# A change to a kernel

A Trainium2 kernel in raw Bass. Each change is traced through the code before it is run; then its result is given, and at the end why.

## The inputs

From the reference program:

~~~python
D_MODEL = 1024
BATCH = 1
SEQ = 256
DEPTH = 2
N_A = DEPTH // 2
N_B = DEPTH - N_A
CONV_W = 3
N_HEADS = 8
HEAD_DIM = D_MODEL // N_HEADS
BLOCK = 256
TOPK = 3
Q_CHUNK = 32
ROT_DIM = HEAD_DIM // 4
ROPE_THETA = 500000.0
MEM_LEN = 256
MEM_HEADS = 4
MEM_HEAD_DIM = D_MODEL // MEM_HEADS
D_FF = ((8 * D_MODEL + 3 * 256 - 1) // (3 * 256)) * 256
EPS = 1e-6
DEPTH_2 = 1
DN_HEADS = 8
DN_HEAD_DIM = 128
DN_WIDTH = DN_HEADS * DN_HEAD_DIM
CONV_K = 5
CHUNK = 64
MLA_HEADS = 8
Q_LORA = 512
KV_LORA = 256
NOPE_DIM = 128
ROPE_DIM = 64
V_DIM = 128
QK_DIM = NOPE_DIM + ROPE_DIM
MLA_WIDTH = MLA_HEADS * V_DIM
ROPE_THETA_2 = 10000.0
Q_BLOCK = 128
N_EXPERTS = 16
CAPACITY_FACTOR = 2
D_EXPERT = 1024
N_BRANCHES = 2
N_MOD = 6
IN_SPLITS = (3 * DN_WIDTH,
             DN_WIDTH,
             2 * DN_HEADS,
             2 * DN_HEADS,
             Q_LORA,
             KV_LORA,
             ROPE_DIM,
             N_BRANCHES * D_MODEL)
N_IN = sum(IN_SPLITS)
def setup_inputs(seed=0):
    out = dict(first_inputs(seed))
    for name, value in second_inputs(seed + 1).items():
        if name != "x":
            out[name + "_2"] = value
    return out
def setup_inputs(seed=0):
    import zlib
    import numpy as np
    out = dict(_drawn_inputs(seed))
    spreads = {}
    factors = {'norm_mem': 8.0,
     'norm_memkv': 8.0,
     'norm_ffn': 3.278,
     'norm_final': 2.714,
     'kv_norm': 8.0,
     'b_mod_2': 4.165,
     'g_mix_2': 5.612,
     'a_log_2': 2.745,
     'dn_o_gain_2': 8.0,
     'q_gain_2': 8.0,
     'w_uq_2': 3.131,
     'kv_gain_2': 8.0,
     'g_ffn_2': 5.005}
    for name, (base, spread) in spreads.items():
        noise = np.random.default_rng([zlib.crc32(name.encode()), seed]).standard_normal(out[name].shape)
        drawn = base * np.exp(spread * noise) if base else spread * noise
        out[name] = __import__('jax').numpy.asarray(drawn.astype(out[name].dtype))
    for name, factor in factors.items():
        out[name] = (out[name] * factor).astype(out[name].dtype)
    return out
~~~

## The kernel

This version passes the check below. Parts that the changes do not touch are left out, as marked.

~~~python
import math
import concourse.bass as bass
import numpy as np
from concourse import mybir
ALU = mybir.AluOpType
ACT = mybir.ActivationFunctionType
F32 = mybir.dt.float32
F32R = mybir.dt.float32r
I32 = mybir.dt.int32
AX_X = mybir.AxisListType.X
P = 128
EPS = 1e-6
RING = 4
LANDED = 2 * 16
AHEAD = 2
CHUNK_W = 2048
BANK = 512
SEQ = 256
D = 1024
KT = D // P
# ... lines 21 to 23 left out
ROT = 32
# ... lines 25 to 28 left out
CH = 64
# ... lines 30 to 42 left out
    def do(self, fn, *after):
        self.n += 1
        def run(e):
            for sem, value in after:
                e.wait_ge(sem, value)
            fn(e).then_inc(self.sem, 1)
        self.ops.append(run)
        return (self.sem, self.n)
    def raw(self, fn):
        self.ops.append(fn)
class Chain:
    def __init__(self, e, sem, base):
        self.e, self.sem, self.base, self.k = e, sem, base, 0
    def link(self, ins):
        self.k += 1
        ins.then_inc(self.sem, 1)
        self.e.wait_ge(self.sem, self.base + self.k)
    def link_but_one(self, ins, last=False):
        self.k += 1
        ins.then_inc(self.sem, 1)
        if self.k > 1:
            self.e.wait_ge(self.sem, self.base + self.k - (0 if last else 1))
def build(nc, A, out):
    sbuf_at = {}
    top = [0]
    def place(name, shape, dt, offset=None):
        size = 4 * int(np.prod(shape[1:]))
        if offset is None:
            offset = top[0]
            top[0] += (size + 31) // 32 * 32
        sbuf_at[name] = offset
        return nc.alloc_sbuf_tensor_at(name, list(shape), dt, offset=BASE + offset)
    BASE = (nc.sbuf_base + 63) // 64 * 64
    S = {n: nc.alloc_semaphore(n) for n in (
# ... lines 77 to 79 left out
    raw_in = [nc.alloc_semaphore(f"raw_in{s}") for s in range(RING)]
# ... lines 81 to 84 left out
    sp = Queue(S["sp_done"], None)
    bank = [nc.alloc_psum_tensor(f"bank{b}", [P, BANK], F32) for b in range(8)]
    G = bank[:4]
# ... lines 88 to 94 stand in the diff
    xn = place("xn", [P, TT, D], F32)
    ident = place("ident", [P, P], F32)
    ones = place("ones", [P, P], F32)
    vcol = place("vcol", [P, 256], F32)
# ... lines 99 to 108 left out
    F0 = top[0]
# ... lines 110 to 115 left out
    def all_used():
        return (S["chunk_used"], RING + st.n)
    def act_evacs():
        return (S["act_evac"], st.evac_a)
    def dve_evacs():
        return (S["dve_evac"], st.evac_v)
    def finish():
        stored = nc.alloc_semaphore("stored")
        waits = [all_used(), dve_evacs(), act_evacs(), (S["dve_done"], dve.n), (S["pool_done"], pool.n)]
# ... lines 125 to 147 left out
    def halves(parts):
        if len(parts) == 2:
            return parts
        (dst, src), = parts
        h = dst.shape[1] // 2
        return [(dst[:, 0:h, :], src[:, 0:h, :]), (dst[:, h:2 * h, :], src[:, h:2 * h, :])]
    def load_chunks(n, source, base):
        def run(e):
# ... lines 156 to 162 stand in the diff
        sp.raw(run)
    def hi_split(e, m, slot):
        e.wait_ge(raw_in[slot], (m - slot) * (LANDED // RING) + LANDED)
        e.wait_ge(S["chunk_used"], m + 1)
        e.activation(whi[slot][:, :], raw[slot][:, :], ACT.Copy).then_inc(S["hi_ready"], 1)
    def lo_split(e, m, slot):
        e.wait_ge(S["hi_ready"], m + 1)
        e.wait_ge(S["chunk_used"], m + 1)
        e.tensor_tensor(wlo[slot][:, :], raw[slot][:, :], whi[slot][:, :].bitcast(F32),
                        ALU.subtract).then_inc(S["lo_ready"], 1)
    def first_splits():
        for m in range(AHEAD):
            act.raw(lambda e, m=m: hi_split(e, m, m % RING))
            dve.raw(lambda e, m=m: lo_split(e, m, m % RING))
    def gemm(n, source, pe_chunk, act_chunk=None, dve_chunk=None, ready=(), act_ready=(),
             dve_ready=(), follow=AHEAD, act_links=0, dve_links=0, banks_of=None):
        base = st.n
        ea, ev = st.evac_a, st.evac_v
        load_chunks(n, source, base)
        tiles = [tiles_of[r] for r in ready if r in tiles_of]
        def run_pe(e):
            for sem, value in ready:
                if (sem, value) not in tiles_of:
                    e.wait_ge(sem, value)
            e.wait_ge(S["act_evac"], ea)
            if banks_of != "act":
                e.wait_ge(S["dve_evac"], ev)
            def one(c, u):
                slot = (base + u) % RING
                st.tiles = tiles[0] if tiles and u == 0 else None
                e.wait_ge(S["hi_ready"], base + c + 1)
                e.wait_ge(S["lo_ready"], RING + base + c + 1)
                if dve_chunk is not None and banks_of != "act":
                    e.wait_ge(S["dve_evac"], ev + c - 3)
                else:
                    e.wait_ge(S["act_evac"], ea + c - 3)
                pe_chunk(e, c, u, slot).then_inc(S["chunk_used"], 1)
            loop(e, n, one)
# ... lines 201 to 206 left out
        def runner(split, chunk, waits, sem, evbase, links, chain):
            def run(e):
                def one(c, u):
                    splits(e, c, u, split)
                    if chunk is not None:
                        if isinstance(c, int) and c == 0:
                            for s_, v_ in waits:
# ... lines 214 to 238 left out
    def cols(W, width=256, first=0):
        K = W.shape[0]
        v = W.rearrange("(k p) n -> p k n", p=P)
        k = K // P
        def source(c, slot):
            return [(slot[:, 0:k * width].rearrange("p (k n) -> p k n", k=k),
                     v[:, :, bass.ds(c * width + first, width)])]
        return source
    def fm_chunk(bh, bl, width=256, kts=KT):
# ... lines 248 to 260 left out
    def tm_chunk(bh, bl, width=256, kts=KT):
# ... lines 262 to 277 left out
    def copy_tm(dst, width=256):
# ... lines 279 to 281 left out
    def add_tm(dst, width=256):
# ... lines 283 to 286 left out
    VROWS = [("norm_mix", 16), ("norm_mem", 16), ("norm_memkv", 16), ("norm_ffn", 16),
             ("kv_norm", 8), ("conv_w", 24), ("g_mix_2", 8), ("g_ffn_2", 8), ("q_gain_2", 4),
             ("kv_gain_2", 2), ("dn_o_gain_2", 1), ("c_2", 8)]
    vat, r = {}, 0
    for n_, k_ in VROWS:
# ... lines 292 to 298 stand in the diff
    x_in = nc.alloc_semaphore("x_in")
    pos_in = nc.alloc_semaphore("positions_in")
# ... lines 301 to 303 left out
    def load_x(e):
        e.dma_start(x[:, :, :], A["x"][0].rearrange("(t p) d -> p t d", p=P)).then_inc(x_in, 16)
    act.raw(load_x)
    def load_vectors(e):
        for n_, k_ in VROWS:
            src = A[n_]
            flat = src.rearrange(" ".join("abc"[:len(src.shape)]) + " -> (" + " ".join("abc"[:len(src.shape)]) + ")")
# ... lines 311 to 321 stand in the diff
    t_eps = pool.do(lambda e: e.memset(eps[:, 0:1], 128 * EPS), t)
    pool.do(lambda e: e.memset(ident[:, :], 0.0))
    pool.do(lambda e: e.memset(swap1[:, :], 0.0))
    t = pool.do(lambda e: e.memset(swap2[:, :], 0.0))
    t_id = pool.do(lambda e: e.affine_select(out=ident[:, :], in_=ident[:, :], compare_op=ALU.not_equal,
                                             fill=1.0, base=0, pattern=[[-1, P]], channel_multiplier=1), t)
    for sw, n_ in ((swap1, ROT), (swap2, ROPE_2)):
# ... lines 329 to 335 left out
    act.raw(lambda e: e.wait_ge(*t_nh))
    for n_ in range(4):
        act.raw(lambda e, n_=n_: e.activation(small[:, 160 + n_:161 + n_], neg_half[:, 0:1], ACT.Copy).then_inc(S["act_evac"], 1))
        act.raw(lambda e, n_=n_: e.activation(small[:, 164 + n_:165 + n_], neg_half[:, 0:1], ACT.Copy).then_inc(S["chunk_used"], 1))
        dve.raw(lambda e, n_=n_: e.memset(small[:, 168 + n_:169 + n_], 0.0).then_inc(S["dve_evac"], 1))
        dve.raw(lambda e, n_=n_: e.memset(small[:, 172 + n_:173 + n_], 0.0).then_inc(S["lo_ready"], 1))
    xfree = {0: None, 1: None, 2: None, 3: None}
# ... lines 343 to 345 left out
    def rstd_rows(src, ready, width):
        s0 = (slot_of["n"] % 8) * 8
        slot_of["n"] += 1
        ss, rs = small[:, s0:s0 + 2], small[:, s0 + 2:s0 + 4]
        a_ = dve.do(lambda e: e.tensor_tensor_reduce(
            out=xn[:, 0, 0:width], in0=src[:, 0, :], in1=src[:, 0, :], scale=1.0, scalar=0.0,
            op0=ALU.mult, op1=ALU.add, accum_out=ss[:, 0:1]), *ready)
        b_ = act.do(lambda e: e.activation(xn[:, 1, 0:width], src[:, 1, :], ACT.Square,
                                           accum_out=ss[:, 1:2]), *ready)
        t = dve.do(lambda e: e.tensor_scalar(rs, ss, 1.0 / width, EPS, ALU.mult, ALU.add), a_, b_)
        t = pool.do(lambda e: e.tensor_tensor(ss, rs, neg_half[:, 0:2], ALU.pow), t, t_nh)
        return ss, t
    def norm_rows(src, ready):
        rs, t = rstd_rows(src, ready, D)
        t0 = dve.do(lambda e: e.tensor_scalar(xn[:, 0, :], src[:, 0, :], rs[:, 0:1], None, ALU.mult), t)
        t1 = act.do(lambda e: e.activation(xn[:, 1, :], src[:, 1, :], ACT.Copy, scale=rs[:, 1:2]), t)
        return [t0, t1]
    def turn_rows(src, ready):
        toks = []
        for j in range(KT // 2):
            w = list(ready) + [t_id] + ([xfree[j]] if xfree[j] else [])
            for kk in range(2):
                for t_ in range(TT):
                    k = 2 * j + kk
                    tp = pe.do(lambda e, j=j, kk=kk, k=k, t_=t_: e.transpose(
                        X[j][:, kk * SEQ + t_ * P:kk * SEQ + (t_ + 1) * P],
                        src[:, t_, k * P:(k + 1) * P], ident[:, :]), *w)
                    w = []
            toks.append(tp)
        return toks
    def split_features(toks, gain, bias, free, also=()):
        tls = []
        for j in range(KT // 2):
            tp = toks[j]
            if bias is None:
                pair = [(2 * j + kk, X[j][:, kk * SEQ:(kk + 1) * SEQ]) for kk in range(2)]
                for k, xj in pair:
                    th = act.do(lambda e, k=k, xj=xj: e.activation(h_hi[:, k, :], xj, ACT.Copy, scale=gain(k)),
                                tp, *free)
                for k, xj in pair:
                    tl = dve.do(lambda e, k=k, xj=xj: e.scalar_tensor_tensor(
                        out=h_lo[:, k, :], in0=xj, scalar=gain(k), in1=h_hi[:, k, :].bitcast(F32),
                        op0=ALU.mult, op1=ALU.subtract), th)
                xfree[j] = tl
                tls += [tl, tl]
                continue
            xt = ht_f[:, j % 2, :, :]
            war = [tls[2 * j - 4]] if j >= 2 else []
            for kk in range(2):
                k = 2 * j + kk
                te = dve.do(lambda e, j=j, kk=kk, k=k, xt=xt: e.tensor_scalar(
                    xt[:, kk, :], X[j][:, kk * SEQ:(kk + 1) * SEQ], gain(k), bias(k), ALU.mult, ALU.add), tp, *also, *war)
            xfree[j] = te
            th = act.do(lambda e, j=j, xt=xt: e.activation(h_hi[:, 2 * j:2 * j + 2, :], xt, ACT.Copy), te, *free)
            tl = dve.do(lambda e, j=j, xt=xt: e.tensor_tensor(
                h_lo[:, 2 * j:2 * j + 2, :], xt, h_hi[:, 2 * j:2 * j + 2, :].bitcast(F32), ALU.subtract), th)
# ... lines 402 to 409 stand in the diff
        def scores(h):
            b = h % 2
# ... lines 412 to 477 left out
        tp = softmax(0, ts)
# ... lines 479 to 487 left out
        xfree[0] = xfree[1] = t_soft[heads - 1]
# ... lines 489 to 501 left out
    PADZ = SEQ + CONV1 - 1
    zT = place("zT", [P, KT, PADZ], F32, offset=F0 + 16384)
# ... lines 504 to 509 stand in the diff
    act.raw(load_mem)
    t = pool.do(lambda e: e.memset(causal[:, :, :], 0.0))
    for t_ in range(TT):
        t = pool.do(lambda e, t_=t_: e.affine_select(
            out=causal[:, t_, :], in_=causal[:, t_, :], compare_op=ALU.is_ge, fill=-1e30,
            base=t_ * P, pattern=[[-1, SEQ]], channel_multiplier=1), t)
    t_causal = t
# ... lines 517 to 526 stand in the diff
        t = pool.do(lambda e, j=j: e.tensor_scalar(ang[:, 0, :], pos_f[:, j, :], invf[:, j:j + 1], None, ALU.mult), tp_, t)
        for q, shift in ((0, 0.25), (1, 0.0)):
# ... lines 529 to 538 left out
    W = A["conv_w_in"][0]
    gemm(8, cols(W), fm_chunk(h_hi, h_lo), act_chunk=lambda e, c, u, ch: e.activation(
        bc_flat[:, bass.ds(c * BANK, BANK)], G[u][:, :], ACT.Copy), ready=[th])
    t_bc = act_evacs()
    for j, (tab, n_) in enumerate(((rope1, ROT), (rope2, ROPE_2))):
# ... lines 544 to 565 left out
    gemm(4, cols(W, first=2 * D), fm_chunk(h_hi, h_lo), dve_chunk=conv_chunk, dve_links=9,
         dve_ready=[t_bc, t_z0, t_rope])
# ... lines 568 to 580 stand in the diff
                ins = e.matmul(dst, qT[:, k, t_ * P:(t_ + 1) * P], kT[:, k, :], start=(k == 2 * h), stop=(k == 2 * h + 1))
            return ins
# ... lines 583 to 589 stand in the diff
            return [(dst[:, :, h, :], W[:, :, h, bass.ds(c * P, P)]) for h in range(2)]
        ta = act_evacs()
        def act_silu(e, c, u, ch):
            e.wait_ge(S["dve_evac"], ev0 + c - 1)
            return e.activation(silu_g[:, u % 2, :], G[u][:, 0:SEQ], ACT.Silu)
        ea0, ev0 = st.evac_a, st.evac_v
        def dve_gate(e, c, u, ch):
            e.wait_ge(S["act_evac"], ea0 + c + 1)
            pr = prod_g[:, u % 2, :]
            ch.link(e.tensor_tensor(pr, silu_g[:, u % 2, :], G[u][:, SEQ:2 * SEQ], ALU.mult))
            ch.link(e.tensor_copy(a_hi[:, bass.ds(c, 1), :], pr.rearrange("p (a t) -> p a t", a=1)))
            return e.tensor_tensor(a_lo[:, bass.ds(c, 1), :], pr.rearrange("p (a t) -> p a t", a=1),
                                   a_hi[:, bass.ds(c, 1), :].bitcast(F32), ALU.subtract)
        gemm(FT, source, fm_chunk(h_hi, h_lo), act_chunk=act_silu, dve_chunk=dve_gate, dve_links=2,
             ready=[tx], act_ready=[tx], dve_ready=[tx])
        Wd = A["ffn_w_down"][l].rearrange("(c k p) n -> p c k n", p=P, k=2)
        def down_source(c, slot):
            return [(slot[:, :].rearrange("p (k n) -> p k n", k=2), Wd[:, bass.ds(c, 1), :, :].rearrange("p a k n -> p (a k) n"))]
        n = FT // 2
        extra = between([tx, all_used()]) if between else None
        down(n, down_source, last)
        for t_ in range(TT):
            for hf in range(2):
                b = 2 * t_ + hf
                xs = x[:, t_, hf * BANK:(hf + 1) * BANK]
                tok = dve.do(lambda e, b=b, xs=xs: e.tensor_tensor(xs, xs, G[b][:, :], ALU.add), all_used())
        return (tok, extra) if between else tok
# ... lines 617 to 630 left out
        base = st.n
        gemm_straight(n, source, chunk, last=last)
    def gemm_straight(n, source, chunk, ready=(), last=False):
        base = st.n
        ea, ev = st.evac_a, st.evac_v
        load_chunks(n, source, base)
        def run_pe(e):
            for sem, value in ready:
                e.wait_ge(sem, value)
            e.wait_ge(S["act_evac"], ea)
            e.wait_ge(S["dve_evac"], ev)
            for c in range(n):
                e.wait_ge(S["hi_ready"], base + c + 1)
                e.wait_ge(S["lo_ready"], RING + base + c + 1)
                chunk(e, c, c % RING, (base + c) % RING).then_inc(S["chunk_used"], 1)
# ... lines 646 to 653 left out
    def rope_fm(buf, tiles, tab, swap, rows, ready, tmp):
# ... lines 655 to 668 left out
        b3 = buf[0:rows, 0:tiles, :]
        t = dve.do(lambda e: e.tensor_tensor(b3, b3, tab[:, 0:1, :].broadcast_to((rows, tiles, SEQ)), ALU.mult), td, tp)
# ... lines 671 to 677 stand in the diff
    th = norm_to_features(x, [tx, t1], lambda k: col("norm_mix", 8 + k), None, [all_used()])
    gemm(4, cols(A["moba_w_q"][0]), fm_chunk(h_hi, h_lo), act_chunk=copy_fm(qT), ready=[th])
    t1 = rope_fm(qT, KT, rope1, swap1, ROT, [act_evacs(), t1, th], xn_rope)
# ... lines 681 to 683 left out
    to = attention(8, 1, 128 ** -0.5, score1, vv, (pb0, pb1), ptb, [act_evacs(), t1, t_causal],
                   causal=causal, free=[all_used()])
    gemm(4, cols(A["moba_w_o"][0]), tm_chunk(a_hi, a_lo), dve_chunk=add_tm(x), ready=[to])
    mem_attention(1, dve_evacs(), t_memkv)
    A0 = sbuf_at["a_hi"]
# ... lines 689 to 762 stand in the diff
    vm = place("vm", [P, TT, D], F32, offset=F0 + 24576)
    AU = 14 * SEQ * 4
# ... lines 765 to 768 left out
    gemm(3, cols(Win, first=C_CQ), fm_chunk(h_hi, h_lo), act_chunk=copy_fm(lat[:, :, :]), ready=[th], act_ready=[th])
# ... lines 770 to 773 left out
    def kr_chunk(e, c, u, slot):
# ... lines 775 to 779 left out
        for t_ in range(TT):
            for k in range(KT):
                w0, w1 = whi[slot][:, k * 96 + 64:k * 96 + 96], wlo[slot][:, k * 96 + 64:k * 96 + 96]
# ... lines 783 to 786 left out
                ins = e.matmul(d_, h_lo[:, k, xs], w0, start=False, stop=(k == KT - 1))
        return ins
    def kr_evac(e, c, u, ch):
        e.activation(krr[:, 0, :], G[u][0:64, 0:SEQ], ACT.Copy)
        return e.activation(ab[:, :, :], G[u][:, SEQ:SEQ + 64].rearrange("p (t n) -> p t n", t=TT), ACT.Copy)
    gemm(1, kr_source, kr_chunk, act_chunk=kr_evac)
    t_lat = act_evacs()
    sq = place("sq", [P, 6, SEQ], F32, offset=XN)
    rl = place("rl", [P, 2, SEQ], F32, offset=XN + 6144)
    t = act.do(lambda e: e.activation(sq[:, :, :], lat[:, :, :], ACT.Square), t_lat, th)
    for j, (k0, k1) in enumerate(((0, 4), (4, 6))):
# ... lines 798 to 800 left out
        t2 = dve.do(lambda e, j=j, n_=(k1 - k0) * P: e.tensor_scalar(rl[:, j, :], X[j][:, 0:SEQ], 1.0 / n_, EPS, ALU.mult, ALU.add), tp, th)
        xfree[j] = t2
        t3 = act.do(lambda e, j=j: e.activation(rl[:, j, :], rl[:, j, :], ACT.Sqrt), t2)
        t3 = dve.do(lambda e, j=j: e.reciprocal(rl[:, j, :], rl[:, j, :]), t3)
# ... lines 805 to 809 left out
    t_l = dve.do(lambda e: e.tensor_tensor(a_lo[:, 8:14, :], lat[:, :, :], a_hi[:, 8:14, :].bitcast(F32), ALU.subtract), t5)
    def uq_chunk(e, c, u, slot):
# ... lines 812 to 816 left out
        for hh in range(2):
            for (m, o, dst) in ((P, 0, G[u][:, hh * SEQ:(hh + 1) * SEQ]),
                                (64, P, X[c % 2][0:64, hh * SEQ:(hh + 1) * SEQ])):
                for k in range(4):
                    a_ = k * 384 + hh * 192 + o
                    w0, w1 = whi[slot][:, a_:a_ + m], wlo[slot][:, a_:a_ + m]
                    e.matmul(dst, w0, a_hi[:, 8 + k, :], start=(k == 0), stop=False)
                    e.matmul(dst, w0, a_lo[:, 8 + k, :], start=False, stop=False)
                    ins = e.matmul(dst, w1, a_hi[:, 8 + k, :], start=False, stop=(k == 3))
        return ins
    def uq_evac(e, c, u, ch):
        e.activation(qn[:, 2 * c:2 * c + 2, :], G[u][:, :].rearrange("p (h t) -> p h t", h=2), ACT.Copy)
        return e.activation(qr[:, 2 * c:2 * c + 2, :], X[c % 2][0:64, :].rearrange("p (h t) -> p h t", h=2), ACT.Copy)
    xfree_at = dict(xfree)
    ea_uq = st.evac_a
    gemm(4, cols(A["w_uq_2"][0], width=384), uq_chunk, act_chunk=uq_evac, ready=[t_l], act_ready=[t_l])
    def ukv_chunk(e, c, u, slot):
        e.wait_ge(S["act_evac"], ea_kv + max(0, c - 3))
        for hh in range(2):
            dst = G[u][:, hh * SEQ:(hh + 1) * SEQ]
            for k in range(2):
                a_ = k * BANK + hh * 256
                w0, w1 = whi[slot][:, a_:a_ + P], wlo[slot][:, a_:a_ + P]
# ... lines 840 to 842 left out
        for t_ in range(TT):
            for hh in range(2):
                dst = X[u][:, t_ * 256 + hh * P:t_ * 256 + (hh + 1) * P]
                for k in range(2):
# ... lines 847 to 851 left out
                    ins = e.matmul(dst, a_lo[:, 12 + k, xs], w0, start=False, stop=(k == 1))
        return ins
    def ukv_evac(e, c, u, ch):
        e.activation(kn[:, 2 * c:2 * c + 2, :], G[u][:, :].rearrange("p (h t) -> p h t", h=2), ACT.Copy)
        return e.activation(vm[:, :, c * 256:(c + 1) * 256], X[u][:, :].rearrange("p (t n) -> p t n", t=TT), ACT.Copy)
    ea_kv = st.evac_a
    gemm(4, cols(A["w_ukv_2"][0], width=512), ukv_chunk, act_chunk=ukv_evac)
    for b in range(4):
        xfree[b] = act_evacs()
    t1 = rope_fm(qr, 8, rope2, swap2, ROPE_2, [act_evacs()], xn_rope)
    t1 = rope_fm(krr, 1, rope2, swap2, ROPE_2, [act_evacs(), t1], xn_rope)
    def score2(e, h, t_, dst):
        e.matmul(dst, qn[:, h, t_ * P:(t_ + 1) * P], kn[:, h, :], start=True, stop=False)
        return e.matmul(dst, qr[:, h, t_ * P:(t_ + 1) * P], krr[:, 0, :], start=False, stop=True)
    to = attention(8, 1, 192 ** -0.5, score2, vm, (pb0, pb1), ptb, [act_evacs(), t1], free=[all_used()])
# ... lines 867 to 871 left out
    gemm(4, cols(Win, first=C_G + D), tm_chunk(h_hi, h_lo), act_chunk=sig_tm(gat, ACT.Sigmoid), act_ready=[to], ready=[])
# ... lines 873 to 913 left out
        cs = slice(64 * b, 64 * b + 64)
        pool.do(lambda e, b=b, cs=cs: e.memset(blk[cs, cs], 1.0), t)
        pool.do(lambda e, b=b, cs=cs: e.memset(hal[cs, b, :], 1.0), t)
        t2 = pool.do(lambda e, b=b, cs=cs: e.memset(tri[cs, :, cs], 1.0), t)
        pool.do(lambda e, cs=cs: e.affine_select(out=id64[cs, :], in_=id64[cs, :], compare_op=ALU.not_equal,
                                                 fill=1.0, base=0, pattern=[[-1, CH]], channel_multiplier=1), t2)
        pool.do(lambda e, cs=cs: e.affine_select(out=tri[cs, 0, cs], in_=tri[cs, 0, cs], compare_op=ALU.is_ge,
                                                 fill=0.0, base=0, pattern=[[1, CH]], channel_multiplier=-1), t2)
        pool.do(lambda e, cs=cs: e.affine_select(out=tri[cs, 1, cs], in_=tri[cs, 1, cs], compare_op=ALU.is_ge,
                                                 fill=0.0, base=0, pattern=[[-1, CH]], channel_multiplier=1), t2)
# ... lines 924 to 939 left out
        t3 = pool.do(lambda e, l=l, lower=lower: e.tensor_tensor(lev[:, l, :], lev[:, l, :], lower, ALU.subtract), t3)
    t3 = pool.do(lambda e: e.tensor_tensor(msk[:, 0, :, :], msk[:, 0, :, :], lev[:, 0:1, :].broadcast_to((P, 2, CH)), ALU.mult), t3)
# ... lines 942 to 946 left out
    t1 = dve.do(lambda e: e.tensor_scalar(s2, s1, -1.0, None, ALU.mult), t)
    t1 = dve.do(lambda e: e.tensor_tensor(s2, s2, s1, ALU.min), t1)
    t1 = act.do(lambda e: e.activation(s2, s2, ACT.Exp), t1)
    t2 = act.do(lambda e: e.activation(dtb[:, 0, :], dtb[:, 0, :], ACT.Exp), (gfin_in, 48))
    t1 = act.do(lambda e: e.activation(s2, s2, ACT.Ln, bias=1.0), t1)
    t1 = dve.do(lambda e: e.scalar_tensor_tensor(out=s1, in0=s1, scalar=0.0, in1=s2, op0=ALU.max, op1=ALU.add), t1, t)
    t1 = dve.do(lambda e: e.scalar_tensor_tensor(out=gg, in0=s1, scalar=-1.0, in1=dtb[:, 0:1, :].broadcast_to((P, TT, 16)),
                                                 op0=ALU.mult, op1=ALU.mult), t1, t2)
# ... lines 955 to 961 left out
        tp = pe.do(lambda e, b=b: e.matmul(X[0][:, 64 + 32 * b:96 + 32 * b], hal[:, b, :], ggf, start=True, stop=True))
    v3 = lambda a_: a_.rearrange("p (t s) -> p t s", t=TT)
    t1 = dve.do(lambda e: e.tensor_copy(gc, v3(X[0][:, 0:32])), tp)
    t2 = dve.do(lambda e: e.tensor_tensor(s1, v3(X[0][:, 32:64]), gc, ALU.subtract), t1)
    t3 = act.do(lambda e: e.activation(glb[:, :, :], X[0][:, 64:128].rearrange("p (b s) -> p b s", b=2), ACT.Exp), tp, t2)
    xfree[0] = t3
    t1 = act.do(lambda e: e.activation(eg, gc, ACT.Exp), t1)
    t2 = act.do(lambda e: e.activation(ek, s1, ACT.Exp), t2)
# ... lines 970 to 973 left out
        cs = slice(c * 256, (c + 1) * 256)
# ... lines 975 to 980 left out
    for grp in range(2):
        h0 = grp * 4
        def conv_source(c, slot, h0=h0):
# ... lines 984 to 991 left out
        def act_pad(e, c, u, ch, silu_of=silu_of, ev0=ev0):
# ... lines 993 to 996 left out
        def dve_conv(e, c, u, ch, h0=h0, ea0=ea0):
# ... lines 998 to 1043 left out
        for n_, (g_, buf) in enumerate(((gc, bsc), (beta, bsc2))):
# ... lines 1045 to 1051 left out
        for n_, buf in enumerate((bsc, bsc2)):
# ... lines 1053 to 1058 left out
        for n_, other in enumerate((kf, qf)):
# ... lines 1060 to 1119 left out
        def scaled(src, dst, g_, *after):
            for t_ in range(TT):
                for d_ in range(2):
                    gv = streams(g_, h0)[:, t_, d_, :].rearrange("p (h a) -> p h a", a=1).broadcast_to((P, 4, P))
                    tok = pool.do(lambda e, t_=t_, d_=d_, gv=gv: e.tensor_tensor(
# ... lines 1125 to 1268 left out
    gemm(4, cols(Win, first=C_Z), tm_chunk(h_hi, h_lo), act_chunk=sig_tm(zs, ACT.Silu), ready=t_o, act_ready=t_o)
# ... lines 1270 to 1322 left out
    E, C = N_EXP, CAP
# ... lines 1324 to 1326 left out
    SG = place("SG", [P, TT, E * C], F32, offset=A0 + 4096)
    GT = place("GT", [P, E // 4, SEQ], F32, offset=A0 + 8192)
# ... lines 1329 to 1345 left out
    def r_chunk(e, c, u, slot):
        for k in range(KT):
            wait_tile(e, k)
            w0, w1 = whi[slot][:, k * E:(k + 1) * E], wlo[slot][:, k * E:(k + 1) * E]
            e.matmul(G[u][0:E, 0:SEQ], w0, h_hi[:, k, :], start=(k == 0), stop=False)
            e.matmul(G[u][0:E, 0:SEQ], w0, h_lo[:, k, :], start=False, stop=False)
            ins = e.matmul(G[u][0:E, 0:SEQ], w1, h_hi[:, k, :], start=False, stop=(k == KT - 1))
        return ins
    gemm(1, r_source, r_chunk, ready=[th], act_ready=cap_free, follow=0,
         act_chunk=lambda e, c, u, ch: e.activation(lg[:, :], G[u][0:E, 0:SEQ], ACT.Copy))
    x_hi, x_lo = (buf[:, :, :].rearrange("p k t -> p (k t)") for buf in (h_hi, h_lo))
    xn2 = xn[:, :, :].rearrange("p t d -> p (t d)")
    t_xhi = act.do(lambda e: e.activation(x_hi, xn2, ACT.Copy), all_used())
    t_xlo = pool.do(lambda e: e.tensor_tensor(x_lo, xn2, x_hi.bitcast(F32), ALU.subtract), t_xhi)
# ... lines 1360 to 1394 left out
    for k in range(KT):
# ... lines 1396 to 1400 left out
        xfree[b] = act.do(lambda e, b=b, k=k: e.activation(xeT[:, k, :], X[b][:, :], ACT.Identity,
                                                           bias=mcol[:, 2, k:k + 1], scale=mcol[:, 3, k:k + 1]), tp, *cap_free)
    done_before = [(S["pe_done"], pe.n), (S["act_done"], act.n), (S["dve_done"], dve.n), act_evacs(), dve_evacs()]
# ... lines 1404 to 1412 stand in the diff
        "expert_y_act", "expert_y_dve", "gates_turned", "expert_group_out"))
    XG, XD, XT = X[0:2], X[2], X[3]
# ... lines 1415 to 1426 left out
    def used(name, x_, j):
        return (e_used, chunk_at[name, x_, j] + 1)
# ... lines 1429 to 1435 stand in the diff
                e.wait_ge(e_used, n_ - NSLOT + 1)
            e.dma_start(wexp[n_ % NSLOT][:, :, :],
                        A[name][0][x_].rearrange("(k p) n -> p k n", p=P)[:, 2 * j:2 * j + 2, :]).then_inc(e_in[n_ % NSLOT], 16)
    sp.raw(sp_experts)
    W4 = D // 4
    def pe_experts(e):
        for w in done_before:
            e.wait_ge(*w)
        def chunk(name, x_, j, dst, lhs):
# ... lines 1445 to 1451 left out
            ins.then_inc(e_used, 1)
# ... lines 1453 to 1592 left out
~~~

## The check

Each version is built for the chip and then run in the instruction-level simulator with its race detector on. The run must end, and the outputs must be finite and agree with the reference within bounds. A version can fail by a data race, a semaphore race, a deadlock, NaN or inf, wrong values, a read of memory that it has not written, or a refusal by the build. The simulator fills memory that was never written with NaN and refuses most reads of bytes that still belong to an earlier tile.

## Change 1, to the kernel above

~~~diff
--- before.py
+++ after.py
@@ -88,7 +88,8 @@
     X = bank[4:]
     raw = [place(f"w_raw{s}", [P, CHUNK_W], F32) for s in range(RING)]
     whi = [place(f"w_hi{s}", [P, CHUNK_W], F32R) for s in range(RING)]
-    wlo = [place(f"w_lo{s}", [P, CHUNK_W], F32R) for s in range(RING)]
+    wlo = [place(f"w_lo{s}", [P, CHUNK_W], F32R, offset=sbuf_at[f"w_raw{s}"]) for s in range(RING)]
+    side = [place(f"w_mod{s}", [P, 2, D], F32) for s in range(RING)]
     x = place("x", [P, TT, D], F32)
     h_hi = place("h_hi", [P, KT, SEQ], F32R)
     h_lo = place("h_lo", [P, KT, SEQ], F32R)
@@ -156,7 +157,7 @@
             def one(c, u):
                 slot = (base + u) % RING
                 m = base + c
-                e.wait_ge(S["lo_ready"], m + 1)
+                e.wait_ge(S["chunk_used"], m + 1)
                 for dst, src in halves(source(c, raw[slot])):
                     e.dma_start(dst, src).then_inc(raw_in[slot], 16)
             loop(e, n, one)
@@ -292,7 +293,7 @@
         vat[n_] = r
         r += k_
     V1 = r
-    vrow = place("vrow", [P, 2, P], F32, offset=F0)
+    vrow = place("vrow", [P, 3, P], F32, offset=F0)
     def col(name, k=0):
         return vcol[:, vat[name] + k:vat[name] + k + 1]
     misc = nc.alloc_semaphore("vectors_in")
@@ -311,11 +312,12 @@
             e.dma_start(vrow[vat[n_]:vat[n_] + k_, 0, :], flat.rearrange("(k p) -> k p", p=P)).then_inc(misc, 16)
         w5 = A["conv_w_2"][0].rearrange("w (k p) -> (w k) p", p=P)
         e.dma_start(vrow[0:CONV2 * 24, 1, :], w5).then_inc(misc, 16)
+        e.dma_start(vrow[0:48, 2, :], A["b_mod_2"].rearrange("a (k p) -> (a k) p", p=P)).then_inc(misc, 16)
         e.dma_start(invf[:, :], A["inv_freq"]).then_inc(pos_in, 16)
         for j, nm in enumerate(("positions", "positions_2")):
             e.dma_start(pos_i[:, j, :], A[nm].broadcast_to((ROPE_2, SEQ))).then_inc(pos_in, 16)
     act.raw(load_vectors)
-    MISC = (misc, 16 * (len(VROWS) + 1))
+    MISC = (misc, 16 * (len(VROWS) + 2))
     t_ones = pool.do(lambda e: e.memset(ones[:, :], 1.0))
     t_nh = pool.do(lambda e: e.memset(neg_half[:, :], -0.5))
     t = pool.do(lambda e: e.memset(eps[:, :], EPS))
@@ -402,8 +404,11 @@
             tls += [tl, tl]
         tiles_of[tls[-1]] = tls
         return tls[-1]
-    def norm_to_features(src, ready, gain, bias, free):
-        return split_features(turn_rows(xn, norm_rows(src, ready)), gain, bias, free)
+    def norm_to_features(src, ready, gain, bias, free, vector=None):
+        rows = norm_rows(src, ready)
+        if vector is not None:
+            modulate(vector)
+        return split_features(turn_rows(xn, rows), gain, bias, free)
     def attention(heads, kts, scale, score, v, pbuf, ptbuf, ready, causal=None, free=(), dh=None):
         t_soft, t_pt, t_pv = {}, {}, {}
         sc0 = 64
@@ -504,6 +509,42 @@
     causal = place("causal", [P, TT, SEQ], F32, offset=F0 + 36928)
     silu_g = place("silu_g", [P, 2, SEQ], F32, offset=F0)
     prod_g = place("prod_g", [P, 2, SEQ], F32, offset=F0 + 2048)
+    KEEP = F0 + 43072
+    MW = D // 4
+    cw = place("cw", [P, KT, 64], F32, offset=F0 + 41024)
+    csil = place("csil", [P, KT], F32, offset=KEEP + 256)
+    mrow = place("mrow", [P, MW], F32, offset=KEEP + 288)
+    bcol = place("bcol", [P, 48], F32, offset=KEEP + 1312)
+    mod_used = nc.alloc_semaphore("mod_used")
+    side_in = [nc.alloc_semaphore(f"mod_in{s}") for s in range(RING)]
+    t_cw0 = pool.do(lambda e: e.memset(cw[:, :, :], 0.0))
+    def modulate(v_):
+        def load(e):
+            for j in range(4):
+                if v_:
+                    e.wait_ge(mod_used, 4 * (v_ - 1) + j + 1)
+                e.dma_start(side[j][:, :, :], A["w_mod_2"][0].rearrange("(k p) n -> p k n", p=P)
+                            [:, 2 * j:2 * j + 2, v_ * D:(v_ + 1) * D]).then_inc(side_in[j], 16)
+        sp.raw(load)
+        free = xfree[3]
+        def run_pe(e):
+            e.wait_ge(*t_cw)
+            e.wait_ge(*free)
+            for j in range(4):
+                e.wait_ge(side_in[j], 16 * (v_ + 1))
+                for kk in range(2):
+                    for c in range(4):
+                        ins = e.matmul(X[3][32 * c:32 * c + 32, 0:MW], cw[:, 2 * j + kk, 32 - v_:64 - v_],
+                                       side[j][:, kk, c * MW:(c + 1) * MW], start=(j == 0 and kk == 0), stop=(j == 3 and kk == 1))
+                ins.then_inc(mod_used, 1)
+        pe.raw(run_pe)
+        done = (mod_used, 4 * v_ + 4)
+        if v_ == 0:
+            xfree[3] = dve.do(lambda e: e.tensor_copy(mrow[:, :], X[3][:, 0:MW]), done)
+        else:
+            xfree[3] = dve.do(lambda e: e.tensor_tensor(mrow[:, :], mrow[:, :], X[3][:, 0:MW], ALU.add), done, t_mod["row"])
+        t_mod["row"] = xfree[3]
+    t_mod = {}
     mem_in = nc.alloc_semaphore("mem_in")
     def load_mem(e):
         e.dma_start(mem[:, :, :], A["mem"][0].rearrange("(t p) d -> p t d", p=P)).then_inc(mem_in, 16)
@@ -517,10 +558,14 @@
     turned = turn_rows(xn, norm_rows(x, [(x_in, 16)]))
     first_splits()
     pe.do(lambda e: e.transpose(G[3][:, 0:V1], vrow[0:V1, 0, :], ident[0:V1, 0:V1]), MISC, t_id)
-    t = pe.do(lambda e: e.transpose(G[3][:, 128:128 + 120], vrow[0:120, 1, :], ident[0:120, 0:120]))
+    pe.do(lambda e: e.transpose(G[3][:, 128:128 + 120], vrow[0:120, 1, :], ident[0:120, 0:120]))
+    t = pe.do(lambda e: e.transpose(G[3][:, 248:296], vrow[0:48, 2, :], ident[0:48, 0:48]))
     dve.do(lambda e: e.tensor_copy(vcol[:, 0:V1], G[3][:, 0:V1]), t)
+    dve.do(lambda e: e.tensor_copy(bcol[:, :], G[3][:, 248:296]))
     t_vcol = dve.do(lambda e: e.tensor_copy(vcol[:, 128:248], G[3][:, 128:248]))
     th = split_features(turned, lambda k: col("norm_mix", k), None, [t_vcol])
+    t = act.do(lambda e: e.activation(csil[:, :], vcol[:, vat["c_2"]:vat["c_2"] + KT], ACT.Silu), t_vcol)
+    t_cw = dve.do(lambda e: e.tensor_copy(cw[:, :, 32:33], csil[:, :].rearrange("p (k a) -> p k a", a=1)), t, t_cw0)
     t = t_swap
     for j in range(2):
         tp_ = pool.do(lambda e, j=j: e.tensor_copy(pos_f[:, j, :], pos_i[:, j, :]), (pos_in, 48))
@@ -568,13 +613,14 @@
     t_conv_out = dve_evacs()
     tiles_of[t_conv_out] = [(S["dve_evac"], ev0 + k // 2 + 1) for k in range(KT)]
     t_memkv = split_features(turn_rows(xn, mem_rows), lambda k: col("norm_memkv", k), None, [all_used()])
+    modulate(0)
     gemm(4, cols(A["conv_w_out"][0]), tm_chunk(a_hi, a_lo), dve_chunk=add_tm(x), ready=[t_conv_out])
     def mem_attention(l, x_ready, tm_):
         W = A["mem_w_kv"][l]
         gemm(4, cols(W), fm_chunk(h_hi, h_lo), act_chunk=copy_fm(kT), ready=[tm_],
              act_ready=[x_ready])
         gemm(4, cols(W, first=D), tm_chunk(h_hi, h_lo), act_chunk=copy_tm(vv))
-        tx = norm_to_features(x, [x_ready], lambda k: col("norm_mem", 8 * l + k), None, [all_used()])
+        tx = norm_to_features(x, [x_ready], lambda k: col("norm_mem", 8 * l + k), None, [all_used()], vector=1 + 3 * l)
         gemm(4, cols(A["mem_w_q"][l]), fm_chunk(h_hi, h_lo), act_chunk=copy_fm(qT), ready=[tx])
         def score(e, h, t_, dst):
             for k in (2 * h, 2 * h + 1):
@@ -583,7 +629,7 @@
         to = attention(4, 2, 256 ** -0.5, score, vv, (pb0, pb1), ptb, [act_evacs(), dve_evacs()], free=[all_used()])
         gemm(4, cols(A["mem_w_o"][l]), tm_chunk(a_hi, a_lo), dve_chunk=add_tm(x), ready=[to])
     def ffn(l, last=False, between=None):
-        tx = norm_to_features(x, [dve_evacs()], lambda k: col("norm_ffn", 8 * l + k), None, [all_used()])
+        tx = norm_to_features(x, [dve_evacs()], lambda k: col("norm_ffn", 8 * l + k), None, [all_used()], vector=2 + 3 * l)
         W = A["ffn_w_gu"][l].rearrange("(k p) (h n) -> p k h n", p=P, h=2)
         def source(c, slot):
             dst = slot[:, :].rearrange("p (k h n) -> p k h n", k=KT, h=2)
@@ -671,7 +717,7 @@
         return dve.do(lambda e: e.tensor_tensor(b3, b3, tmp[0:rows, 0:tiles, :], ALU.add), t)
     mem_attention(0, dve_evacs(), t_memkv)
     tx = ffn(0)
-    th = norm_to_features(x, [tx], lambda k: col("kv_norm", k), None, [all_used()])
+    th = norm_to_features(x, [tx], lambda k: col("kv_norm", k), None, [all_used()], vector=3)
     gemm(4, cols(A["w_kv"]), fm_chunk(h_hi, h_lo), act_chunk=copy_fm(kT), ready=[th])
     t1 = rope_fm(kT, KT, rope1, swap1, ROT, [act_evacs(), th], xn_rope)
     gemm(4, cols(A["w_kv"], first=D), tm_chunk(h_hi, h_lo), act_chunk=copy_tm(vv))
@@ -689,74 +735,63 @@
     XN = sbuf_at["xn"]
     mem_done = [all_used(), dve_evacs(), act_evacs()]
     gt = place("gt", [P, 2, D], F32, offset=F0)
-    mod = place("mod", [P, 6, D], F32, offset=F0 + 8192)
+    gtb = place("gtb", [P, 2, D], F32, offset=F0 + 24576)
     gfin = place("gfin", [P, D], F32, offset=F0 + 36928)
-    KEEP = F0 + 43072
     mcol = place("mcol", [P, 4, KT], F32, offset=KEEP)
     dtb = place("dtb", [P, 2, 16], F32, offset=KEEP + 128)
-    mod_in, gfin_in = nc.alloc_semaphore("mod_in"), nc.alloc_semaphore("gfin_in")
+    mexp = place("mexp", [P, D], F32, offset=F0 + 8192)
+    sel = place("sel", [P, 2, P], F32, offset=F0 + 12288)
+    srow = place("srow", [P, 32], F32, offset=F0 + 13312)
+    gt_in, gfin_in = nc.alloc_semaphore("gt_in"), nc.alloc_semaphore("gfin_in")
     def load_late(e):
         for w in mem_done:
             e.wait_ge(*w)
-        e.dma_start(mod[:, :, :].rearrange("p v d -> p (v d)"),
-                    A["b_mod_2"].broadcast_to((P, 6 * D))).then_inc(mod_in, 16)
+        for j, v_ in enumerate((2, 5)):
+            e.dma_start(gtb[:, j, :], A["b_mod_2"][:, v_ * D:(v_ + 1) * D].broadcast_to((P, D))).then_inc(gt_in, 16)
         e.dma_start(gfin[:, :], A["norm_final"].rearrange("(a d) -> a d", a=1).broadcast_to((P, D))).then_inc(gfin_in, 16)
         for j, nm in enumerate(("a_log_2", "dt_bias_2")):
             e.dma_start(dtb[:, j, :], A[nm].rearrange("a b c -> a (b c)").broadcast_to((P, 16))).then_inc(gfin_in, 16)
     act.raw(load_late)
-    def modulation_operand(after):
-        csil = place("csil", [P, KT], F32, offset=KEEP + 256)
-        cb = place("cb", [P, KT, P], F32, offset=XN)
-        t = act.do(lambda e: e.activation(csil[:, :], vcol[:, vat["c_2"]:vat["c_2"] + KT], ACT.Silu), t_vcol)
-        for k in range(KT):
-            t2 = dve.do(lambda e, k=k: e.tensor_scalar(cb[:, k, :], ones[:, :], csil[:, k:k + 1], None, ALU.mult), t, t_ones, *after)
-        t3 = act.do(lambda e: e.activation(h_hi[:, :, 0:P], cb[:, :, :], ACT.Copy), t2, all_used())
-        t4 = dve.do(lambda e: e.tensor_tensor(h_lo[:, :, 0:P], cb[:, :, :], h_hi[:, :, 0:P].bitcast(F32), ALU.subtract), t3)
-        return t4
-    tx, t4 = ffn(1, between=modulation_operand)
+    def modulation_rows(after):
+        row = t_mod["row"]
+        t0 = dve.do(lambda e: e.memset(mexp[:, :], 0.0), *after)
+        for c in range(4):
+            cs = slice(32 * c, 32 * c + 32)
+            t1 = dve.do(lambda e, c=c, cs=cs: e.tensor_copy(mexp[cs, c * MW:(c + 1) * MW], mrow[cs, :]), t0, row)
+        t = dve.do(lambda e: e.tensor_reduce(srow[:, :], ident[:, :].rearrange("p (c v) -> p v c", c=4), AX_X, ALU.add), t_id, *after)
+        for j, v_ in enumerate((2, 5)):
+            t2 = dve.do(lambda e, j=j, v_=v_: e.tensor_scalar(sel[:, j, :], ones[:, :], srow[:, v_:v_ + 1], None, ALU.mult), t)
+        for h in range(2):
+            tp = pe.do(lambda e, h=h: e.transpose(X[0][:, h * P:(h + 1) * P], mrow[:, h * P:(h + 1) * P], ident[:, :]), row, xfree[0])
+        for j, (v_, gain) in enumerate(((0, None), (1, "g_mix_2"), (3, None), (4, "g_ffn_2"))):
+            src = X[0][:, 0:2 * P].rearrange("p (h c v) -> p c h v", h=2, c=4)[:, :, :, v_]
+            t = dve.do(lambda e, j=j, v_=v_, src=src: e.tensor_tensor(
+                mcol[:, j, :].rearrange("p (c h) -> p c h", h=2), src,
+                bcol[:, 8 * v_:8 * v_ + 8].rearrange("p (c h) -> p c h", h=2), ALU.add), tp)
+            if gain:
+                t = dve.do(lambda e, j=j, gain=gain: e.scalar_tensor_tensor(
+                    out=mcol[:, j, :], in0=mcol[:, j, :], scalar=1.0, in1=vcol[:, vat[gain]:vat[gain] + KT],
+                    op0=ALU.add, op1=ALU.mult), t)
+        xfree[0] = t
+        tcol = t
+        for j in range(2):
+            for hf in range(2):
+                b = 1 + hf
+                hs = slice(hf * BANK, (hf + 1) * BANK)
+                tp = pe.do(lambda e, j=j, b=b, hs=hs: e.matmul(X[b][:, :], sel[:, j, :], mexp[:, hs], start=True, stop=True),
+                           t1, t2, xfree[b])
+                xfree[b] = dve.do(lambda e, j=j, b=b, hs=hs: e.tensor_tensor(
+                    gt[:, j, hs], gtb[:, j, hs], X[b][:, :], ALU.add), tp, (gt_in, 32))
+        return tcol
+    tx, tcol = ffn(1, between=modulation_rows)
     C_Z, C_B, C_CQ, C_CKV, C_KR, C_G = 3072, 4096, 4128, 4640, 4896, 4960
-    def mod_chunk(e, c, u, slot):
-        for k in range(KT):
-            w0, w1 = whi[slot][:, k * 256:(k + 1) * 256], wlo[slot][:, k * 256:(k + 1) * 256]
-            e.matmul(G[u][:, 0:256], h_hi[:, k, 0:P], w0, start=(k == 0), stop=False)
-            e.matmul(G[u][:, 0:256], h_hi[:, k, 0:P], w1, start=False, stop=False)
-            ins = e.matmul(G[u][:, 0:256], h_lo[:, k, 0:P], w0, start=False, stop=(k == KT - 1))
-        return ins
-    mflat = mod[:, :, :].rearrange("p v d -> p (v d)")
-    def modulation(n, first):
-        gemm(n, cols(A["w_mod_2"][0], first=first * 256), mod_chunk, ready=[t4, tx], dve_ready=[(mod_in, 16)],
-             dve_chunk=lambda e, c, u, ch: e.tensor_tensor(
-                 mflat[:, bass.ds(c * 256 + first * 256, 256)], mflat[:, bass.ds(c * 256 + first * 256, 256)],
-                 G[u][:, 0:256], ALU.add))
-    modulation(3, 0)
-    rs, t = rstd_rows(x, [tx, t4], D)
+    rs, t = rstd_rows(x, [tx], D)
     for t_ in range(TT):
         t_x0 = dve.do(lambda e, t_=t_, rs=rs: e.scalar_tensor_tensor(
             out=x[:, t_, :], in0=x[:, t_, :], scalar=rs[:, t_:t_ + 1], in1=gfin[:, :],
             op0=ALU.mult, op1=ALU.mult), t, (gfin_in, 48))
-    turned = turn_rows(xn, norm_rows(x, [t_x0, t4]))
-    modulation(5, 3)
-    t_mod = dve_evacs()
-    dg = place("dg", [P, KT, P], F32, offset=XN + 4096)
-    def columns(j, v_, gain, after):
-        t = dve.do(lambda e: e.tensor_tensor(
-            dg[:, :, :], mod[:, v_, :].rearrange("p (k q) -> p k q", k=KT),
-            ident[:, :].rearrange("p (a q) -> p a q", a=1).broadcast_to((P, KT, P)), ALU.mult), t_mod, t_id, *after)
-        t = dve.do(lambda e: e.tensor_reduce(mcol[:, j, :], dg[:, :, :], AX_X, ALU.add), t)
-        if gain:
-            t = dve.do(lambda e: e.scalar_tensor_tensor(
-                out=mcol[:, j, :], in0=mcol[:, j, :], scalar=1.0, in1=vcol[:, vat[gain]:vat[gain] + KT],
-                op0=ALU.add, op1=ALU.mult), t)
-        return t
-    tcol = columns(0, 0, None, turned)
-    tcol = columns(1, 1, "g_mix_2", [tcol])
-    modulation(16, 8)
-    t_mod = dve_evacs()
+    turned = turn_rows(xn, norm_rows(x, [t_x0]))
     th = split_features(turned, lambda k: mcol[:, 1, k:k + 1], lambda k: mcol[:, 0, k:k + 1], [all_used()], also=[tcol])
-    tcol = columns(2, 3, None, [tcol])
-    tcol = columns(3, 4, "g_ffn_2", [tcol])
-    tg = dve.do(lambda e: e.tensor_copy(gt[:, 0, :], mod[:, 2, :]), t_mod)
-    tg = dve.do(lambda e: e.tensor_copy(gt[:, 1, :], mod[:, 5, :]), t_mod)
     Win = A["w_in_2"][0]
     qn = place("qn", [P, 8, SEQ], F32, offset=F0 + 8192)
     kn = place("kn", [P, 8, SEQ], F32, offset=F0 + 16384)
@@ -1404,9 +1439,8 @@
     NCH = 12 * E
     NSLOT = 3 * RING
     first = st.n
-    places = [("w_raw", 0), ("w_hi", RING), ("w_lo", 2 * RING)]
-    wexp = [place(f"w_exp{n_}_{i}", [P, 2, D], F32, offset=8192 * (at + (first + i) % RING))
-            for n_, at in places for i in range(RING)]
+    wexp = [place(f"w_exp{n_}_{i}", [P, 2, D], F32, offset=sbuf_at[f"{n_}{(first + i) % RING}"])
+            for n_ in ("w_mod", "w_raw", "w_hi") for i in range(RING)]
     e_in = [nc.alloc_semaphore(f"expert_in{s}") for s in range(NSLOT)]
     e_used, e_silu, e_hid, e_turned, e_hT, e_yea, e_yev, e_gates, e_out = (nc.alloc_semaphore(n_) for n_ in (
         "expert_chunk_used", "expert_silu", "expert_hidden", "expert_turned", "expert_hidden_T",
@@ -1429,7 +1463,7 @@
     def sp_experts(e):
         for n_, (name, x_, j) in enumerate(order()):
             if n_ < RING:
-                e.wait_ge(S["lo_ready"], first + n_ + 1)
+                e.wait_ge(mod_used, 24)
             elif n_ < NSLOT:
                 e.wait_ge(S["chunk_used"], first + n_ % RING + 1)
             else:
~~~

### Trace

1. Hunks in order.
- `wlo` moves onto `raw`; four `side` buffers (8192 B each) are added.
- The SP load gate moves from `lo_ready` to `chunk_used`.
- `vrow` grows to 3 planes, with a `b_mod_2` load, and `MISC` gets +2 instead of +1.
- `norm_to_features` may call `modulate`.
- New: `cw`, `mrow`, `bcol`, `mod_used`, `side_in`, and `modulate` on bank X[3]; `csil` moves here.
- A third transpose goes into G[3]; then come `bcol` and `t_cw`.
- Calls with v = 0, 1+3l, 2+3l and 3.
- The modulation gemms are replaced by `modulation_rows` (X[0..2], `mexp`, `sel`, `srow`, `gtb`, `gt`).
- Experts use `w_mod`, `w_raw` and `w_hi`; the first four wait for `mod_used` 24.

2. Can a load overwrite a live `wlo`? The load of chunk m waits `chunk_used >= m + 1`. ACT gives four increments first, so m=0..3 pass on those. At m=4 the value 5 needs PE's chunk 0; at m=9, value 10 needs chunk 5, the same slot 1. PE used that chunk only after `hi_ready` and `lo_ready`, so both split reads of raw are over too. The last load follows the same formula.

3. Does `lo_split` destroy raw before `hi_split` reads it? It waits `hi_ready >= m+1`. It then reads and writes the same addresses element by element. A two-input VectorE op has no 2-port mode, so the half-way split that breaks partial overlap does not arise, and here the overlap is exact. Partially loaded chunks (kr: 768 of 2048 columns) leave old lo values in the rest. These are finite, unused, and ordered before the ACT read by `chunk_used`. Semaphore `raw_in[slot]`: m=slot waits 32, m=slot+4 waits 64, with only one chunk in flight per slot.

4. Is the order of the first increments sound? ACT issues its four `chunk_used` increments before `first_splits`, and its queue is strict FIFO. PE's first increment needs `hi_ready` 1, which comes later on ACT. No PE increment can stand in for them.

5. Space: `wlo` gives up 32768 B and `side` takes 32768 B, so F0 stays put. Of the F0 tiles that the change places: `cw` 41024..43072 (8*64*4 = 2048), ending at KEEP; `csil` KEEP+256..288; `mrow` to 1312; `bcol` to 1504. `gfin` ends at 36928+4096 = 41024, so it misses `cw`. `causal` ends at 38976. `vrow` now ends at F0+1536. Whether another early tile (positions, rope tables) sits at F0+1024 or F0+41024 is in lines left out; that cannot be settled here.

6. Vector load: `MISC` counts 12 rows plus conv_w_2 plus b_mod_2 = 14, and (12+2)*16 = 224 matches. `V1` = 127, so G[3] columns 0:127, 128:248 and 248:296 are disjoint. The new transpose reads 48 written rows. DVE copies `bcol` after an op that waited for t, and before `t_vcol`. `th` depends on `t_vcol`, so the gemm does not touch G[3] early.

7. `modulate` stationary: column 32 of `cw` holds silu(c), and the rest is zero from `t_cw0`. Slice `32 - v_:64 - v_` places it at v: v=0 gives 0; v=3 gives 29..61, index 3; v=5 gives 27..59, index 5. Outputs at partitions 0, 32, 64 and 96 are legal column tiles. `start` for each c clears only its own quadrant of bank X[3], so four open groups coexist as the Trainium skill's PSUM page allows. Every quadrant receives all 32 rows, so the DVE copy of 128 partitions reads written data.

8. `mod_used`: only the last matmul of each j increments, and matmuls complete in program order, so the other c's are finished. Values for v: 4v+1..4v+4. The SP reload of `side[j]` waits `4 * (v_ - 1) + j + 1`: v=1, j=0 waits 1; v=3, j=2 waits 11; v=5, j=3 waits 20. `side_in[j]` then expects 16(v+1), never with two DMAs in flight.

9. Deadlock? Preceding gemms leave ahead-splits of the next gemm on ACT and DVE, whose loads sit behind the `modulate` loads on SP. Those loads wait for PE's `modulate(v-1)`, which stands before the gemms just run. For v=0 they wait for nothing. PE's `modulate(v)` waits for `t_cw`, the old `xfree[3]`, and side loads; all precede it. Its DVE evacuation follows `norm_rows` and needs only PE. No cycle.

10. Bank X[3]: PE waits `free`. Then `xfree[3]` becomes the evacuation, which `turn_rows` reads for j=3. `modulate(0)` comes after `t_memkv` set it, so it is not None. Accumulation into `mrow` waits for `t_mod["row"]`, which closes the same-engine read-after-write.

11. Calls: 0; mem 0 gives 1; ffn 0 gives 2; kv_norm gives 3; mem 1 gives 4; ffn 1 gives 5. Six times four is 24, matching the expert wait. `modulation_rows` runs after 5, inside ffn(1).

12. `modulation_rows` values: row 32c+v of `mrow` holds columns c*256.. of vector v. Transpose h gives partition p, column 32c+v = feature (2c+h)*128+p. The view `p c h v` and mcol's `(c h)` agree on k=2c+h, and `bcol[:, 8v+k]` has the same order. Each of these DVE ops has one PSUM input. `srow[p, v]` is 1 where p mod 32 = v; `sel` selects those rows, and the block-diagonal `mexp` makes the product the full 1024-wide row on every partition. PE waits for t1, t2 and `xfree[b]`; t1 is the last of four in-order copies.

13. Does `gt` at F0 hit `silu_g`/`prod_g`? Those belong to the gu gemm; DVE gates precede it on DVE, and each gate waited for its ACT write, so no ACT write is pending. `mexp`, `sel` and `srow` wait for `*after`, directly or through t. `gtb` has two DMAs and DVE waits for 32; `load_late` sits on ACT before ffn(1). `vm` reuses `gtb` and `qn` reuses `mexp` much later.

14. Removed waits: `t4` protected `cb` in xn, which is gone. `rstd_rows` waits for tx, the final DVE add, after the ffn transposes. `also=[tcol]` covers mcol. `tg` and the old `t_mod` tokens are gone; later readers of `gt` lie in omitted lines.

15. Experts: n<4 go to `w_mod` after `mod_used` 24. n=4..11 go to raw and hi slot (first+i)%4 after `chunk_used` first+i+1, i.e. chunk first+i-4 used. This also covers the aliased `wlo`.

16. Weighing: no printed line leads to a fault. The riskiest new access is the DMA into the shared raw/lo slot, closed by `e.wait_ge(S["chunk_used"], m + 1)`. The remaining doubt is the placement of `cw`, `mrow` and the longer `vrow` against unseen tiles. The forecast is a pass.

Verdict before the run: it passes the check (chance of passing: 73 in 100).

### Result

The version read memory that it had not written, or went out of bounds.

~~~text
RuntimeError: Attempt to read data for sbuf tensor w_raw1_50 (id: 7) accessed memory that's potentially conflicting with
  - w_lo1_58 (line 74, 
~~~

## Trying a fix

The message names `w_raw1_50` (id 7) as the tile being read and `w_lo1_58` as the conflicting one; its `line 74` belongs to `w_lo1_58`, and the rest is cut. Step 3 saw the state but dismissed it. `lo_split` writes all 2048 columns through `wlo`, now at `raw`'s offset. A partial chunk then loads only a prefix, yet `hi_split` reads all of `raw[slot]`. The kr chunk loads 768 columns; counting `gemm` chunks with 22 and 11 per ffn makes it likely chunk 133, slot 1. Chunks of `w_uq_2` (4*384 = 1536), `w_ukv_2` (1024) and likely the router (8*16 = 128) slip likewise. Every byte of `raw` must be rewritten before each split. `load_chunks` serves all these gemms, so one fill there, completed before the loads, mends every place.

~~~diff
--- before.py
+++ after.py
@@ -79,4 +79,6 @@
         "hi_ready", "lo_ready", "chunk_used", "act_evac", "dve_evac")}
     raw_in = [nc.alloc_semaphore(f"raw_in{s}") for s in range(RING)]
+    raw_filled = nc.alloc_semaphore("raw_filled")
+    fills = [0]
     pe = Queue(S["pe_done"], S["pe_chain"])
     act = Queue(S["act_done"], S["act_chain"])
@@ -154,4 +156,8 @@
         return [(dst[:, 0:h, :], src[:, 0:h, :]), (dst[:, h:2 * h, :], src[:, h:2 * h, :])]
     def load_chunks(n, source, base):
+        partial = sum(int(np.prod(dst.shape[1:])) for dst, src in source(0, raw[0])) < CHUNK_W
+        fill0 = fills[0]
+        if partial:
+            fills[0] += n
         def run(e):
             def one(c, u):
@@ -159,4 +165,7 @@
                 m = base + c
                 e.wait_ge(S["chunk_used"], m + 1)
+                if partial:
+                    e.dma_start(raw[slot][:, :], A["w_mod_2"][0][0:P, 0:CHUNK_W]).then_inc(raw_filled, 16)
+                    e.wait_ge(raw_filled, (fill0 + c) * 16 + 16)
                 for dst, src in halves(source(c, raw[slot])):
                     e.dma_start(dst, src).then_inc(raw_in[slot], 16)
~~~

Each partial chunk now has all 2048 columns of `raw` rewritten after `chunk_used` frees the slot. SP waits for the fill before issuing the two loads, so `raw_in` still counts 32 per chunk and orders the split after the fill. The added semaphore has one DMA in flight, and no tile space is added. The remaining risks are a left-out source that dislikes the shape probe, and later tiles near `mrow` that the first fault hid. Chance of passing: 77 in 100.

The patched version passed the check.

The run confirms that filling narrow slots removes the refused read (the patched version was not run on a chip). The patch keeps the change, but it only satisfies the check: the columns it adds are ones whose split results no printed matmul reads, so by the printed code the results stay the same. The price is an extra full-slot DMA, and a wait before that chunk's loads, for each narrow chunk. "Every byte of `raw` must be rewritten" is too strong: splits cut to the loaded columns would serve. The widths of the kr and router chunks and the chunk number rested partly on left-out lines.

## Why change 1 failed

The rule comes from the check's text: most reads of bytes that still belong to an earlier tile are refused. Before the change `wlo` had its own bytes, so the tail of `raw` held older loads under its own name. No printed matmul reads the split results of the extra columns; by the printed code, a chip would give the same numbers (not run): only the checker objects.

The trace in hindsight. Step 3 went wrong. It found the state at fault, "Partially loaded chunks (kr: 768 of 2048 columns) leave old lo values in the rest", and closed it with "finite, unused, and ordered". That addresses race, NaN and values, but not the check's own rule about bytes that still belong to another tile.

The printed code showed it beforehand: `wlo` and `raw` are separate `place` tensors at one offset, `hi_split` reads `[:, :]`, and `cols(A["w_uq_2"][0], width=384)` loads less than that.

Step 2 compared only chunk order, not the extent loaded against the extent read. Step 16 called the shared slot closed by `e.wait_ge(S["chunk_used"], m + 1)`, a wait that orders accesses but fills no columns. Its "no printed line leads to a fault" was therefore false, and the doubt it kept, about unseen placements, was not where the fault lay. The patched version keeps that wait and adds the missing fill. Of the counts, 224 for `MISC` in step 6 and 24 for `mod_used` in step 11 hold.

To carry over. When two named tensors are placed on the same bytes, compare the columns each refill writes with the columns each later read takes, for the narrowest chunk too. Ordering and unused results do not satisfy a check on whose bytes are read.
